# A change to a kernel

A Trainium2 kernel in raw Bass. Each change is traced through the code before it is run; then its result is given, and at the end why.

## The inputs

From the reference program:

~~~python
D_MODEL = 1024
BATCH = 1
SEQ = 512
DEPTH = 2
DEC_BATCH = 8
DEC_SEQ = 1
PAST_LEN = 512
PAGE_SIZE = 128
N_A_LAYERS = DEPTH // 2
N_B_LAYERS = DEPTH - N_A_LAYERS
SSM_EXPAND = 2
SSM_WIDTH = SSM_EXPAND * D_MODEL
SSM_GROUP = 16
SSM_GROUPS = SSM_WIDTH // SSM_GROUP
SSM_STATE = 64
SSM_CHUNK = 128
DT_MIN = 0.001
DT_MAX = 0.1
HEAD_DIM = 64
N_HEADS = D_MODEL // HEAD_DIM
ATTN_WIDTH = N_HEADS * HEAD_DIM
DILATION_GROUPS = ((128, 1), (512, 4), (2048, 16))
N_GROUPS = len(DILATION_GROUPS)
MAX_WINDOW = max(w for w, _ in DILATION_GROUPS)
ALIBI_MAX_EXP = 8.0
RMS_EPS = 1e-6
NEG_INF = -1e30
kernel_name = 'yoco_s5_dilated_alibi_step'
~~~

The reference program's inputs, by name, type and shape:

~~~text
x_prompt: float32 [1, 512, 1024]
x_sample: float32 [8, 1, 1024]
state_s5_re: float32 [1, 8, 128, 64]
state_s5_im: float32 [1, 8, 128, 64]
cache_kv: float32 [8, 512, 2, 16, 64]
a_norm_pre: float32 [1, 1024]
a_w_in: float32 [1, 1024, 4096]
a_lam_re: float32 [1, 128, 64]
a_lam_im: float32 [1, 128, 64]
a_log_dt: float32 [1, 128]
a_b_re: float32 [1, 128, 64, 16]
a_b_im: float32 [1, 128, 64, 16]
a_c_re: float32 [1, 128, 16, 64]
a_c_im: float32 [1, 128, 16, 64]
a_d: float32 [1, 2048]
a_w_glu: float32 [1, 2048, 4096]
a_b_glu: float32 [1, 4096]
a_w_out: float32 [1, 2048, 1024]
a_norm_post: float32 [1, 1024]
kv_norm: float32 [1024]
w_kv: float32 [1024, 2048]
b_norm_pre: float32 [1, 1024]
b_w_in: float32 [1, 1024, 4096]
b_w_out: float32 [1, 1024, 1024]
b_norm_post: float32 [1, 1024]
~~~

## The kernel

This version passes the check below. Parts that the changes do not touch are left out, as marked.

~~~python
import math
from contextlib import ExitStack
import concourse.bass as bass
from concourse import mybir
F32 = mybir.dt.float32
F32R = mybir.dt.float32r
ALU = mybir.AluOpType
ACT = mybir.ActivationFunctionType
AX_X = mybir.AxisListType.X
P = 128
D = 1024
DT = D // P
W2 = 2048
WT = W2 // P
SEQ = 512
NS = 8
TOK = SEQ + NS
# ... lines 18 to 20 left out
CH = 16
# ... lines 22 to 30 left out
V_APRE, V_APOST, V_KV, V_BPRE, V_BPOST, V_D, V_BGLU = 0, 8, 16, 24, 32, 40, 56
NVEC = 88
N_HEADS = 16
HD = 64
# ... lines 35 to 38 left out
        self.base = (nc.sbuf_base + 63) // 64 * 64
        self.end = nc.sbuf_usable_end
    def at(self, name, shape, offset, dtype=F32):
        size = 4
        for n in shape[1:]:
            size *= n
        size = (size + 31) // 32 * 32
        assert self.base + offset + size <= self.end, (name, offset, size, self.end - self.base)
        return self.nc.alloc_sbuf_tensor_at(name, shape, dtype, offset=self.base + offset), offset + size
class Dense:
    def __init__(self, nc, mem, name, units, first):
        def sem(x):
            return nc.alloc_semaphore(f"{name}_{x}")
        self.nc = nc
        self.mem = mem
        self.units = units
        self.first = first
# ... lines 56 to 59 left out
        self.acc_free = [sem("acc_free0"), sem("acc_free1")]
# ... lines 61 to 63 left out
    def split_hi(self, act, n, s, turn):
        act.wait_ge(self.landed[s], 16 * (turn + 1))
        act.wait_ge(self.unit_read, n + 1)
        act.activation(self.mem.wh[s][:, :, :], self.mem.raw[s][:, :, :], ACT.Copy).then_inc(self.hi_ready, 1)
    def split_lo(self, pool, n, s):
        pool.wait_ge(self.hi_ready, n + 1)
        pool.tensor_tensor(self.mem.wl[s][:, :, :], self.mem.raw[s][:, :, :],
                           self.mem.wh[s][:, :, :].bitcast(F32), ALU.subtract).then_inc(self.lo_ready, 1)
    def start(self, pe):
        pe.sem_inc(self.unit_read, 2)
        for a in range(2):
            pe.sem_inc(self.acc_free[a], 1)
    def load_first(self, sp, before=None, total=0):
        for n in range(2):
            if before:
                sp.wait_ge(before.lo_ready, total + n + 1)
            sp.dma_start(self.mem.raw[n][:, :, :], self.first[n]).then_inc(self.landed[n], 16)
# ... lines 81 to 83 left out
    def split_hi_first(self, act, before=None, total=0):
        for n in range(2):
            act.wait_ge(self.landed[n], 16)
            if before:
                act.wait_ge(before.unit_read, total + n + 1)
            act.activation(self.mem.wh[n][:, :, :], self.mem.raw[n][:, :, :], ACT.Copy).then_inc(self.hi_ready, 1)
    def split_lo_first(self, pool):
        pool.sem_inc(self.lo_ready, 2)
        for n in range(2):
            self.split_lo(pool, n, n)
    def wait_tile(self, eng, t):
        eng.wait_ge(self.unit_read, (t + 1) * self.units + 2)
# ... lines 96 to 98 left out
    def products(self, a, s, xh, xl, k0, first, last, wait_block=None):
        nc, mem = self.nc, self.mem
# ... lines 101 to 110 left out
    def first_tiles(self, pe, xh, xl, wait_block):
        nc, mem = self.nc, self.mem
        for a in range(2):
            pe.wait_ge(self.acc_free[a], 1)
        pe.wait_ge(self.lo_ready, 4)
        for k in range(8):
            wait_block(k)
            for a in range(2):
                for i, (w, x) in enumerate(((mem.wh, xh), (mem.wh, xl), (mem.wl, xh))):
                    for lo, hi in CUTS:
                        ins = nc.tensor.matmul(mem.acc[a][:, 256 + lo:256 + hi], w[a][:, k, :], x[:, k, lo:hi],
                                               start=k == 0 and i == 0, stop=k == 7 and i == 2)
                if k == 7:
                    ins.then_inc(self.unit_read, 1)
# ... lines 125 to 128 left out
    def tile(self, pe, t, a, turn, xh, xl):
        pe.wait_ge(self.acc_free[a], turn + 1)
# ... lines 131 to 133 left out
def columns(acc):
    return acc[:, 256:256 + TOK]
# ... lines 136 to 152 left out
def plan(nc):
    mem = Memory(nc)
    o = 0
    mem.ident, o = mem.at("ident", [P, P], o)
    mem.ones, o = mem.at("ones", [P, P], o)
    mem.vec, o = mem.at("vec", [P, NVEC], o)
    mem.cst, o = mem.at("cst", [P, 8], o)
    o = 2048
    mem.xT, o = mem.at("xT", [P, DT, TOK], o)
    mem.acth_at = o
    mem.acth, o = mem.at("act_hi", [P, WT, TOK], o, F32R)
    mem.actl_at = o
    mem.actl, o = mem.at("act_lo", [P, WT, TOK], o, F32R)
    mem.ring_at = o
    mem.raw, mem.wh, mem.wl = [], [], []
    for s in range(2):
        t, o = mem.at(f"raw{s}", [P, 8, P], o)
        mem.raw.append(t)
    for s in range(2):
        t, o = mem.at(f"w_hi{s}", [P, 8, P], o, F32R)
        mem.wh.append(t)
# ... lines 174 to 179 stand in the diff
    mem.XH, o = mem.at("XH", [P, 2, NP, YC], R)
    mem.Ct, o = mem.at("Ct", [P, 2, NP, CH], o)
    mem.apow, o = mem.at("apow", [P, L + 1, 2, NP], o)
    mem.kts, o = mem.at("kernel_rows", [P, WT, 2 * P - CH], o)
    mem.p3_at = o
    mem.Xs, o = mem.at("Xs", [P, 2, NP, NS], o)
    mem.scan_at = o
    mem.Bt, o = mem.at("Bt", [P, 2, NP, CH], o)
# ... lines 188 to 198 stand in the diff
    ldt, a = mem.at("ldt", [NP, 2], a)
    dtr, a = mem.at("dtr", [NP, 2], a)
# ... lines 201 to 204 left out
    acc, aux = mem.acc, mem.aux
    w_in = blocks(ten["a_w_in"][0, :, :])
    mem.u_proj = dn = Dense(nc, mem, "u_proj", 1, [w_in[:, :, cols(n)] for n in range(2)])
    with ExitStack() as ctx:
        def sem(x):
            return nc.alloc_semaphore(f"setup_{x}")
        x_in, v_in, c_in, h_in, l_in, b_in = (sem(x) for x in ("x_in", "vec_in", "c_in", "h0_in", "lam_in", "b_in"))
        masks = sem("masks")
# ... lines 213 to 220 stand in the diff
            for ri, name in enumerate(("a_lam_re", "a_lam_im")):
                sp.dma_start(lam[:, ri, :], ten[name][0, :, :].rearrange("(c e) p -> c (e p)", e=2)).then_inc(l_in, 16)
            sp.dma_start(ldt[:, :], ten["a_log_dt"][0, :].rearrange("(c e) -> c e", e=2)).then_inc(l_in, 16)
            xp = ten["x_prompt"][0, :, :].rearrange("(c j) d -> j c d", j=L)
# ... lines 225 to 248 stand in the diff
            pool.memset(mem.ident[:, :], 0.0).then_inc(masks, 1)
            pool.memset(mem.ones[:, :], 1.0)
# ... lines 251 to 253 left out
            pool.affine_select(out=mem.ident[:, :], in_=mem.ident[:, :], compare_op=ALU.not_equal, fill=1.0,
                               base=0, pattern=[[-1, P]], channel_multiplier=1).then_inc(masks, 1)
            dn.split_lo_first(pool)
        @block.tensor
        def _(pe):
            dn.start(pe)
            nm.start(pe)
            pe.wait_ge(masks, 3)
            pe.wait_ge(rows, 1)
# ... lines 263 to 268 stand in the diff
                    pe.wait_ge(x_moved, f - 1)
                for b in range(4):
# ... lines 271 to 284 stand in the diff
                for t in range(4):
                    ins = nc.tensor.transpose(aux[2 + r % 2][:, P * t:P * t + P], crow[:, r // 2, 4 * (r % 2) + t, :],
                                              mem.ident[:, :])
                ins.then_inc(full, 1)
            pe.wait_ge(h_in, 32)
            for ri in range(2):
                pe.wait_ge(free, 12 + ri)
                for s in range(NS):
                    ins = nc.tensor.transpose(aux[2 + ri][:, NP * s:NP * s + NP], h0row[:, ri, s, :], mem.ident[0:NP, 0:NP])
# ... lines 294 to 314 stand in the diff
            def link(ins):
                count[0] += 1
# ... lines 317 to 319 left out
            dtb = dtr[:, :].unsqueeze(2).broadcast_to([NP, 2, ST])
            for q in range(2):
# ... lines 322 to 327 stand in the diff
            magic = 1.5 * 2.0 ** 23
            parts = (6.28125, 0.0019340515136718750, 2 * math.pi - 6.28125 - 0.0019340515136718750)
# ... lines 330 to 339 left out
            v.sem_inc(a_in, 1)
# ... lines 341 to 356 left out
            link(v.tensor_tensor(dw[:, 14, :], dw[:, 14, :], dw[:, 15, :], ALU.subtract))
# ... lines 358 to 360 left out
            for n in (1, 2, 4):
# ... lines 362 to 365 left out
                v.tensor_tensor(tm[:, 1, 0:n, :], ai, bi, ALU.mult)
                v.tensor_tensor(tm[:, 2, 0:n, :], ar, bi, ALU.mult)
# ... lines 368 to 373 stand in the diff
                v.tensor_tensor(tm[:, 1, 0, :], ai, ci, ALU.mult)
                v.tensor_tensor(tm[:, 2, 0, :], ar, ci, ALU.mult)
# ... lines 376 to 394 stand in the diff
        def sem(x):
            return nc.alloc_semaphore(f"{name}_{x}")
        self.nc, self.mem, self.name = nc, mem, name
        self.sq = []
        self.tmp = []
        for s in range(2):
            t, at = mem.at(f"{name}_sq{s}", [P, TOK], at)
            self.sq.append(t)
        for s in range(2):
            t, at = mem.at(f"{name}_tmp{s}", [P, TOK], at)
            self.tmp.append(t)
        self.root, at = mem.at(f"{name}_root", [P, TOK], at)
        self.rstd, at = mem.at(f"{name}_rstd", [P, TOK], at)
        self.end = at
        self.squared, self.summed = sem("squared"), sem("summed")
        self.rooted, self.rstd_ready = sem("rooted"), sem("rstd_ready")
        self.scaled, self.act_hi, self.act_lo = sem("scaled"), sem("act_hi"), sem("act_lo")
    def start(self, pe):
        pe.sem_inc(self.summed, 2)
# ... lines 414 to 416 left out
    def add(self, pe, f, q, first=False, last=False):
# ... lines 418 to 422 left out
    def take_root(self, act):
        act.wait_ge(self.summed, DT + 2)
        for h, (lo, hi) in enumerate(CUTS):
            ins = act.activation(self.root[:, lo:hi], self.mem.aux[h][:, 0:hi - lo], ACT.Sqrt,
                                 scale=1.0 / D, bias=self.mem.cst[:, 0:1])
        ins.then_inc(self.rooted, 1)
    def invert(self, v):
        v.wait_ge(self.rooted, 1)
        v.reciprocal(self.rstd[:, :], self.root[:, :]).then_inc(self.rstd_ready, 1)
        v.wait_ge(self.rstd_ready, 1)
    def apply(self, v, gains, first, n0=0):
        mem = self.mem
        def low(f):
            v.wait_ge(self.act_hi, n0 + f + 1)
            v.tensor_tensor(mem.actl[:, first + f, :], self.tmp[f % 2][:, :],
                            mem.acth[:, first + f, :].bitcast(F32), ALU.subtract).then_inc(self.act_lo, 1)
        for f in range(DT):
            if f >= 2:
                v.wait_ge(self.act_lo, n0 + f - 1)
            v.scalar_tensor_tensor(self.tmp[f % 2][:, :], mem.xT[:, f, :], mem.vec[:, gains + f:gains + f + 1],
                                   self.rstd[:, :], ALU.mult, ALU.mult).then_inc(self.scaled, 1)
            if f >= 1:
                low(f - 1)
        low(DT - 1)
        v.wait_ge(self.act_lo, n0 + DT)
    def apply_tile(self, v, gains, first, f, n0):
        mem = self.mem
        v.scalar_tensor_tensor(self.tmp[f % 2][:, :], mem.xT[:, f, :], mem.vec[:, gains + f:gains + f + 1],
                               self.rstd[:, :], ALU.mult, ALU.mult).then_inc(self.scaled, 1)
        v.wait_ge(self.act_hi, n0 + f + 1)
        v.tensor_tensor(mem.actl[:, first + f, :], self.tmp[f % 2][:, :],
                        mem.acth[:, first + f, :].bitcast(F32), ALU.subtract).then_inc(self.act_lo, 1)
        v.wait_ge(self.act_lo, n0 + f + 1)
    def apply_tile_hi(self, act, first, f, n0):
        act.wait_ge(self.scaled, n0 + f + 1)
        act.activation(self.mem.acth[:, first + f, :], self.tmp[f % 2][:, :], ACT.Copy).then_inc(self.act_hi, 1)
    def apply_hi(self, act, first, n0=0):
        for f in range(DT):
            act.wait_ge(self.scaled, n0 + f + 1)
            act.activation(self.mem.acth[:, first + f, :], self.tmp[f % 2][:, :], ACT.Copy).then_inc(self.act_hi, 1)
NB = 8
# ... lines 464 to 476 left out
def states(nc, mem, ten, dram):
    U = []
# ... lines 479 to 482 left out
    ust = []
# ... lines 484 to 488 left out
    mem.a8, o = mem.at("a8_matrix", [P, 2, 2, NP], o)
# ... lines 490 to 492 left out
    terms, _ = mem.at("pair_terms", [P, 2, 2, BP, NC // 2], a - 4 * BP * L * CH)
    total, _ = mem.at("pair_sum", [P, 2, BP, NC // 2], a)
# ... lines 495 to 501 left out
    aux = mem.aux
# ... lines 503 to 505 left out
    with ExitStack() as ctx:
        def sem(x):
            return nc.alloc_semaphore(f"states_{x}")
        dn = mem.u_proj
        mem.z_proj = nxt = Dense(nc, mem, "z_proj", 1, [w[:, :, W2 + P * n:W2 + P * n + P] for n in range(2)])
        zeroed = sem("zeroed")
        u_copied, u_stored = sem("u_copied"), sem("u_stored")
# ... lines 513 to 521 left out
        def _(sp):
# ... lines 523 to 529 left out
            def store_and_gather(b, s, turn):
                for i in range(2):
                    sp.wait_ge(u_copied, 2 * b + i + 1)
                    sp.dma_start(su[cols(2 * b + i), :], ust[i][:, :]).then_inc(u_stored, 16)
                sp.wait_ge(u_stored, 32 * b + 64)
                sp.wait_ge(x_full, 4 * b + 4)
                sp.wait_ge(chunks_stored[s], 16 * turn + 16)
                for j in range(L):
                    sp.dma_start(U[s][CH * j:CH * j + CH, :, NS:XC], su_p[j, :, cols(b, BG), :]).then_inc(U_in[s], 16)
                sp.dma_start(U[s][0:CH, :, NS + C_FIRST:UC], su_s[:, cols(b, BG), :]).then_inc(U_in[s], 16)
                sp.dma_start(U[s][P - CH:P, :, 0:NS], su_s[:, cols(b, BG), :]).then_inc(U_in[s], 16)
            sp.sem_inc(u_stored, 32)
            for s in range(2):
                sp.sem_inc(chunks_stored[s], 16)
# ... lines 544 to 550 left out
            paired(sp, 2, NB, batch)
            nxt.load_first(sp, dn, WT)
            store_chunks(NB - 2, 0, NB // 2 - 1)
            store_and_gather(NB - 1, 1, NB // 2 - 1)
            store_chunks(NB - 1, 1, NB // 2 - 1)
            for s in range(2):
                sp.wait_ge(chunks_stored[s], 16 * (NB // 2) + 16)
        @block.gpsimd
        def _(pool):
            for s in range(2):
                pool.memset(U[s][:, :, :], 0.0).then_inc(zeroed, 1)
            pool.memset(cbd[:, :, :, :, :], 0.0).then_inc(zeroed, 1)
            pool.memset(mem.kts[:, :, P:2 * P - CH], 0.0)
            paired(pool, 2, WT, lambda n, q, h: dn.split_lo(pool, n, q))
# ... lines 565 to 576 stand in the diff
                    act.activation(tabT[:, 2 * r:2 * r + 2, :, :],
                                   aux[r % 2][:, :].rearrange("p (c z m) -> p c z m", c=2, z=2),
                                   ACT.Copy).then_inc(tr_free, 1)
            def copy_x(b):
                for r in range(4):
                    act.wait_ge(x_full, 4 * (b + 2) + r + 1)
                    x = aux[2 + r % 2][:, 0:4 * XC].rearrange("p (c z n) -> p c z n", c=2, z=2)
                    pair = bass.ds(b * BP + 2 * r, 2)
                    act.activation(mem.XH[:, :, pair, 1:NC + 1].rearrange("p z c n -> p c z n"), x[:, :, :, NS:XC], ACT.Copy)
                    act.activation(mem.Xs[:, :, pair, :].rearrange("p z c n -> p c z n"), x[:, :, :, 0:NS],
# ... lines 587 to 601 stand in the diff
            copy_x(NB - 1)
        @block.vector
        def _(v):
            v.sem_inc(mul_done, 1)
            v.memset(skip[:, 0:P - CH], 0.0)
            v.tensor_reduce(skip[:, P - CH:P], mem.ident[:, :].rearrange("p (g i) -> p i g", i=CH), AX_X,
# ... lines 608 to 614 left out
            def build(b, tab):
                def coef(z):
                    return mem.cb[:, :, z, cols(b, BP)].rearrange("p j c -> p c j").unsqueeze(3).broadcast_to([P, BP, L, CH])
                def inp(z):
                    return mem.Bt[:, z, cols(b, BP), :].unsqueeze(2).broadcast_to([P, BP, L, CH])
                for z in range(2):
# ... lines 621 to 624 left out
                    v.tensor_tensor(tab[:, :, z, :], t1[:, :, :, :].rearrange("p c j i -> p c (j i)"),
                                    t2[:, :, :, :].rearrange("p c j i -> p c (j i)"),
                                    ALU.subtract if z == 0 else ALU.add).then_inc(mul_done, 1)
                v.wait_ge(mul_done, 6 * b + 7)
                for e in range(2):
                    q = slice(64 * e, 64 * e + 64)
# ... lines 631 to 636 stand in the diff
                    ins = v.scalar_tensor_tensor(mem.kts[:, bass.ds(2 * b + t, 1), 0:P].rearrange("p o k -> p (o k)"), skip[:, :], mem.vec[:, bass.ds(V_D + 2 * b + t, 1)],
                                                 aux[2][:, P * t:P * t + P], ALU.mult, ALU.add)
                ins.then_inc(k_moved, 1)
            def batch(b, q, h, first=False):
# ... lines 641 to 650 stand in the diff
        @block.tensor
        def _(pe):
            pe.sem_inc(x_full, 8)
            pe.sem_inc(x_free, 2)
            pe.sem_inc(tr_free, 2)
# ... lines 656 to 699 left out
def c_table(mem, v, b, t1, t2, out, mul, n):
# ... lines 701 to 704 left out
    for z in range(2):
# ... lines 706 to 710 left out
        if z == 0:
            v.tensor_tensor(out[:, :, 0, :], a, d, ALU.subtract).then_inc(mul, 1)
        else:
            v.scalar_tensor_tensor(out[:, :, 1, :], a, -1.0, d, ALU.mult, ALU.subtract).then_inc(mul, 1)
    v.wait_ge(mul, 6 * n + 7)
def gate_and_scan(nc, mem, ten, dram):
    o = mem.scan_at
    zst = []
# ... lines 719 to 729 left out
    mem.C_early, a = mem.at("c_tab_early", [P, BP, 2, P], a)
    mem.terms, _ = mem.at("couple_terms", [P, 2, 2, BP, NC // 2], a)
    t1, a = mem.at("c_early_t1", [P, BP, L, CH], a)
    mem.total, _ = mem.at("couple_sum", [P, 2, BP, NC // 2], a)
    t2, a = mem.at("c_early_t2", [P, BP, L, CH], a)
    terms, total = mem.terms, mem.total
    a, mem.U_early = mem.actl_at + DT * TOK * 4, []
# ... lines 737 to 740 left out
    aux = mem.aux
    w = blocks(ten["a_w_in"][0, :, :])
    with ExitStack() as ctx:
        def sem(x):
            return nc.alloc_semaphore(f"scan_{x}")
        dn = mem.z_proj
        z_copied, u_early, mul = sem("z_copied"), sem("u_early"), sem("c_table")
# ... lines 748 to 752 left out
        def _(sp):
            for s in range(2):
                sp.sem_inc(z_stored[s], 16)
            def store(m, i):
                sp.wait_ge(z_copied, m + 1)
                sp.dma_start(dram["z"][cols(m), :], zst[i][:, :]).then_inc(z_stored[i], 16)
# ... lines 759 to 764 left out
            for i in range(2):
                store(WT - 2 + i, i)
            sp.wait_ge(s_free, 5)
            for z, (pn, sn) in enumerate((("p_re", "s_re"), ("p_im", "s_im"))):
# ... lines 769 to 772 left out
            for s in range(2):
                sp.wait_ge(z_stored[s], 16 * (WT // 2) + 16)
        @block.gpsimd
        def _(pool):
# ... lines 777 to 794 stand in the diff
                v.tensor_tensor(s1[:, z, :], mem.apow[:, L, z, :], mem.apow[:, L, z, :], ALU.mult)
            ins = v.tensor_tensor(s1[:, 2, :], mem.apow[:, L, 0, :], mem.apow[:, L, 1, :], ALU.mult)
            ins.then_inc(step, 1)
            couple(mem, v, mem.a8, NB - 1, 1, 2, terms, total, chain, 0)
# ... lines 799 to 802 left out
            for z in range(2):
                v.tensor_tensor(a16[:, z, z, :], s1[:, 0, :], s1[:, 1, :], ALU.subtract)
# ... lines 805 to 831 left out
            v.sem_inc(ended, 1)
            for b in range(NB // 2):
                couple(mem, v, mem.a8, b, 0, 1, terms, total, chain, b + 1)
            v.sem_inc(mul, 1)
# ... lines 836 to 843 left out
        def _(pe):
# ... lines 845 to 848 left out
            for r in range(5):
                if r == 4:
                    pe.wait_ge(s_free, 1)
                for q in range(4 * r, min(4 * r + 4, 18)):
                    ins = nc.tensor.transpose(aux[r % 4][0:NP, P * (q % 4):P * (q % 4) + P], flat[:, q, :], mem.ident[:, :])
                ins.then_inc(s_full, 1)
def outputs(nc, mem, ten, dram):
    o = mem.p3_at
    T, U, Yt, yt, C8 = [], [], [], [], []
    for s in range(2):
        for name, shape, l in (("toeplitz", [P, L, BG * CH], T), ("Uy", [P, BG, YC], U),
# ... lines 860 to 867 stand in the diff
    for s in range(2):
        t, o = mem.at(f"c_tab{s}", [P, BP, 2, P], o)
        C8.append(t)
    C8 = [mem.C_early] + [C8[b % 2] for b in range(1, NB)]
    U = mem.U_early + [U[b % 2] for b in range(2, NB)]
    w_glu = blocks(ten["a_w_glu"][0, :, :])
    mem.glu = nxt = Dense(nc, mem, "glu", 2, [w_glu[:, 8 * n:8 * n + 8, W2:W2 + P] for n in range(2)])
    assert o <= mem.rest
    acc, aux = mem.acc, mem.aux
    with ExitStack() as ctx:
        def sem(x):
            return nc.alloc_semaphore(f"outputs_{x}")
# ... lines 880 to 888 left out
        def _(sp):
# ... lines 890 to 893 left out
            sp.wait_ge(mul, 6 * (NB - 1) + 1)
# ... lines 895 to 900 left out
        def _(pe):
# ... lines 902 to 948 left out
            nxt.early_tile(pe, mem.acth, mem.actl, lambda k: pe.wait_ge(lo_r, k + 3))
        @block.scalar
        def _(act):
            def copy_t(m):
# ... lines 953 to 955 left out
                act.activation(T[m // 2 % 2][:, :, P * (m % 2):P * (m % 2) + P],
                               acc[0][:, :].rearrange("p (j k) -> p j k", j=L), ACT.Copy).then_inc(t_moved, 1)
            def copy_y(m):
                if m >= 2:
                    act.wait_ge(r_full, m - 1)
                for h in range(2):
                    act.wait_ge(y_full, 2 * m + h + 1)
                    act.activation(Yt[m % 2][:, :, :].rearrange("n j (c e o) -> n e j c o", e=2, o=CH)[:, h, :, :, :],
                                   aux[2 * (m % 2) + h][0:YC, :].rearrange("n (c j o) -> n j c o", c=4, j=L),
                                   ACT.Copy).then_inc(y_moved, 1)
            def gelu(m):
                act.wait_ge(r_full, m + 1)
                act.wait_ge(lo_r, m + 1)
                act.activation(yt[m % 2][:, :], columns(acc[1]), ACT.Gelu_apprx_tanh).then_inc(gel, 1)
                act.wait_ge(gel, m + 1)
                act.activation(mem.acth[:, m, :], yt[m % 2][:, :], ACT.Copy).then_inc(hi_r, 1)
# ... lines 972 to 981 left out
        def _(v):
            v.sem_inc(lo_r, 2)
            v.sem_inc(mul, 1)
            def build(b):
# ... lines 986 to 988 left out
                v.sem_inc(tab, 1)
                if b <= NB // 2:
                    couple(mem, v, mem.a8, b + 3, 0, 1, mem.terms, mem.total, chain, b - 1)
            def low(m):
                v.wait_ge(hi_r, m + 1)
                v.tensor_tensor(mem.actl[:, m, :], yt[m % 2][:, :], mem.acth[:, m, :].bitcast(F32),
                                ALU.subtract).then_inc(lo_r, 1)
            build(1)
            for b in range(1, NB):
                low(2 * b - 2)
                if b + 1 < NB:
                    build(b + 1)
                low(2 * b - 1)
            for m in range(WT - 2, WT):
                low(m)
def glu(nc, mem, ten, dram):
    o = mem.rest
# ... lines 1006 to 1014 stand in the diff
    with ExitStack() as ctx:
        def sem(x):
            return nc.alloc_semaphore(f"gate_{x}")
        dn = mem.glu
        w_out = blocks(ten["a_w_out"][0, :, :])
# ... lines 1020 to 1025 stand in the diff
        def _(sp):
            def tile(i, s, h, have=0):
                for a in range(have, 2):
                    for u in range(2):
                        at = bass.ds((i + WT) * P - a * W2, P)
                        dn.load(sp, 4 * i + 2 * a + u, u, w[:, 8 * u:8 * u + 8, at])
                sp.wait_ge(prod, i + 1)
                sp.dma_start(zt[s][:, :], dram["z"][cols(i), :]).then_inc(z_in[s], 16)
            sp.sem_inc(prod, 2)
            tile(0, 0, 0, 2)
            paired(sp, 1, WT, tile)
            nxt.load_first(sp, dn, 4 * WT)
# ... lines 1038 to 1043 left out
        def _(pe):
            paired(pe, 1, 2 * WT, lambda m, a, h: dn.tile(pe, m, a, h, mem.acth, mem.actl))
            nxt.start(pe)
            pe.wait_ge(dn.acc_free[0], WT + 1)
            nxt.early_tile(pe, mem.yh, mem.yl, lambda k: pe.wait_ge(lo_r, k + 3))
        @block.scalar
        def _(act):
            def high(i, s):
                act.wait_ge(prod, i + 3)
                act.activation(mem.yh[:, bass.ds(i, 1), :].rearrange("p o n -> p (o n)"), yt[s][:, :], ACT.Copy).then_inc(hi_r, 1)
            def tile(i, s, h, first=False):
                if not first:
                    dn.split_hi(act, 4 * i, 0, 2 * i)
                    dn.split_hi(act, 4 * i + 1, 1, 2 * i)
                    high(i - 1, 1 - s)
                dn.split_hi(act, 4 * i + 2, 0, 2 * i + 1)
                dn.wait_tile(act, 2 * i)
# ... lines 1061 to 1066 stand in the diff
            paired(act, 1, WT, tile)
            high(WT - 1, 1)
            nxt.split_hi_first(act, dn, 4 * WT)
# ... lines 1070 to 1084 stand in the diff
                                mem.yh[:, at, :].rearrange("p o n -> p (o n)").bitcast(F32), ALU.subtract).then_inc(lo_r, 1)
            v.sem_inc(lo_r, 2)
            paired(v, 0, WT, tile)
def residual(nc, mem, name, dn, ten_w, units, xh, xl, gains, o_at, norm_at, natural=False, next_norm=None,
             nxt=None):
    ot, _ = mem.at(f"{name}_o", [P, DT, TOK], o_at)
    w = blocks(ten_w)
    with ExitStack() as ctx:
        def sem(x):
            return nc.alloc_semaphore(f"{name}_{x}")
        nm = Norm(nc, mem, name + "_post", norm_at)
# ... lines 1096 to 1112 left out
        def _(act):
            def square(m, q, h):
                act.wait_ge(dn.acc_free[q], h + 2)
# ... lines 1116 to 1139 left out
        def _(pe):
# ... lines 1141 to 1152 left out
            if next_norm:
                next_norm.start(pe)
                pe.wait_ge(nm.rooted, 1)
# ... lines 1156 to 1158 left out
        def _(v):
            def tile(m, a, h):
                dn.wait_tile(v, m)
                x = ot[:, bass.ds(m, 1), :].rearrange("p o n -> p (o n)")
                if natural:
                    v.tensor_copy(x[:, 0:SEQ].rearrange("p (j c) -> p j c", j=L),
                                  columns(mem.acc[a])[:, 0:SEQ].rearrange("p (c j) -> p j c", j=L))
                    v.tensor_copy(x[:, SEQ:TOK], columns(mem.acc[a])[:, SEQ:TOK]).then_inc(dn.acc_free[a], 1)
                else:
                    v.tensor_copy(x, columns(mem.acc[a])).then_inc(dn.acc_free[a], 1)
            paired(v, 0, DT, tile)
            nm.invert(v)
            for f in range(DT):
                if f >= 2:
                    v.wait_ge(added, 2 * f - 2)
                v.scalar_tensor_tensor(nm.tmp[f % 2][:, :], ot[:, f, :], mem.vec[:, gains + f:gains + f + 1],
                                       nm.rstd[:, :], ALU.mult, ALU.mult).then_inc(added, 1)
                v.wait_ge(added, 2 * f + 1)
                v.tensor_tensor(mem.xT[:, f, :], mem.xT[:, f, :], nm.tmp[f % 2][:, :], ALU.add).then_inc(added, 1)
            v.wait_ge(added, 2 * DT)
def ssm_out(nc, mem, ten, dram):
    mem.kv_norm = Norm(nc, mem, "norm_kv", mem.glu_end + 6 * TOK * 4)
    wk = blocks(ten["w_kv"])
    mem.proj = Dense(nc, mem, "proj", 1, [wk[:, :, cols(n)] for n in range(2)])
# ... lines 1183 to 1195 left out
def mixer(nc, mem, ten, dram):
# ... lines 1197 to 1202 left out
    vT, qT, S, PT = [], [], [], []
# ... lines 1204 to 1207 left out
    knat, _ = mem.at("k_block", [P, 4, D], o)
# ... lines 1209 to 1248 left out
    for n, at in enumerate([x + half * i for i in range(4) for x in (mem.rest, k_end, k_end + 4 * half)] +
                           [s_at, s_at + half, q_at, q_at + half]):
# ... lines 1251 to 1261 left out
    ot, _ = mem.at("attn_out", [P, DT, TOK], mem.acth_at)
    kR, _ = mem.at("k_residue", [P, DT, TOK], mem.acth_at)
    zb, _ = mem.at("zb", [P, DT, TOK], mem.actl_at)
    mem.ylo, _ = mem.at("o_lo", [P, DT, TOK], mem.acth_at, F32R)
    mem.yhi, _ = mem.at("o_hi", [P, DT, TOK], mem.actl_at, F32R)
    acc, aux = mem.acc, mem.aux
# ... lines 1268 to 1272 left out
    mem.b_out = nxt = Dense(nc, mem, "b_out", 1, [w_out[:, :, cols(n)] for n in range(2)])
# ... lines 1274 to 1297 left out
    with ExitStack() as ctx:
        def sem(x):
            return nc.alloc_semaphore(f"mix_{x}")
        dn, nm = mem.proj, mem.kv_norm
# ... lines 1302 to 1308 left out
        gated, y_hi, y_lo = sem("gated"), sem("y_hi"), sem("y_lo")
# ... lines 1310 to 1312 left out
        c_in, v_in, vn_in = sem("d_constants_in"), [sem(f"v_in{s}") for s in range(NS)], sem("v_new_in")
# ... lines 1314 to 1320 left out
        def _(sp):
# ... lines 1322 to 1331 left out
            def tables():
                sp.wait_ge(nm.act_lo, 2 * DT)
# ... lines 1334 to 1352 left out
            def v_rows(n):
                s, z = divmod(n, 2)
                at = slice(0, SEQ - 3, 4) if z else slice(SEQ - P, SEQ)
                sp.dma_start(V[n][:, :], cache[s, at, 1, :]).then_inc(v_in[s], 16)
            def small_tables():
                sp.dma_start(drow[:, 0:P], const[:, 1328:1328 + P]).then_inc(c_in, 16)
                sp.dma_start(scol[:, :], const[:, 1328 + P:1331 + P]).then_inc(c_in, 16)
                sp.dma_start(pick[:, :], const[:, 1331 + P:1331 + P + NS]).then_inc(c_in, 16)
# ... lines 1361 to 1387 left out
            sp.dma_start(vnew[:, :], ten["s_kv"][:, SEQ - 1, 1, :, :].rearrange("s h d -> s (h d)")).then_inc(vn_in, 16)
            for n in range(9, 12):
                v_rows(n)
            for n in range(2):
                sp.wait_ge(dn.lo_ready, TILES + n + 1)
                sp.dma_start(mem.raw[n][:, :, :], nxt.first[n]).then_inc(nxt.landed[n], 16)
# ... lines 1394 to 1415 left out
        def _(pe):
# ... lines 1417 to 1436 left out
            def scores(n):
                f, _, r, _ = unit(n)
                if n == 0:
                    pe.wait_ge(dn.acc_free[1], DT + 1)
# ... lines 1441 to 1485 left out
            def value_rows(part):
# ... lines 1487 to 1491 left out
                for s in range(4 * part, 4 * part + 4):
                    pe.wait_ge(v_in[s], 32)
# ... lines 1494 to 1517 left out
            def turn_new_kv():
                pe.wait_ge(kv_ready, 2 * DT)
                nc.tensor.transpose(aux[3][:, 0:P], kvs[:, :, :, :].rearrange("p z f s -> p (z f s)"),
                                    mem.ident[:, :]).then_inc(smp_full, 1)
# ... lines 1522 to 1541 left out
            dn.first_tiles(pe, *xk, lambda k: pe.wait_ge(nm.act_lo, k + 1))
# ... lines 1543 to 1547 left out
            pe.wait_ge(nm.act_lo, 2 * DT)
# ... lines 1549 to 1747 left out
        def _(act):
# ... lines 1749 to 1775 left out
            def q_tile(t):
# ... lines 1777 to 1788 left out
                act.activation(by_residue(qT[f % 2][:, g, :]),
                               x[:, 0:SEQ].rearrange("p (j r c) -> p j r c", j=2, r=4), ACT.Copy,
                               scale=HD ** -0.5).then_inc(q_ready, 1)
# ... lines 1792 to 1814 left out
            def high(f):
                act.wait_ge(gated, f + 1)
                act.activation(mem.yhi[:, f, 0:SEQ], ot[:, f, 0:SEQ], ACT.Copy).then_inc(y_hi, 1)
# ... lines 1818 to 1871 left out
def write_y(nc, mem, ten, dram):
    yo, o = mem.at("y_rows", [P, 4, D], mem.acth_at)
    ys, o = mem.at("y_sample_rows", [NS, D], o)
    acc = mem.acc
    with ExitStack() as ctx:
        def sem(x):
            return nc.alloc_semaphore(f"write_{x}")
        full, moved_a, moved_v, stored = sem("transposed"), sem("moved_act"), sem("moved_dve"), sem("stored")
# ... lines 1880 to 1922 left out
def trunk(nc, ten, phases=99):
    mem = plan(nc)
# ... lines 1925 to 1929 left out
    with ExitStack() as ctx:
        mem.acc = [ctx.enter_context(nc.psum_tensor(f"acc{a}", [P, 1024], F32)) for a in range(2)]
        mem.aux = [ctx.enter_context(nc.psum_tensor(f"aux{a}", [P, 512], F32)) for a in range(4)]
        mem.cache_moved = nc.alloc_semaphore("cache_moved")
# ... lines 1934 to 1943 left out
    at = 4 * (n % 32)[:, None, None] + np.arange(4)[None, :, None]
# ... lines 1945 to 1960 left out
    arrays, ten = {}, {}
# ... lines 1962 to 1964 left out
        ten[name] = nc.dram_tensor(name, a.shape, mybir.dt.from_np(a.dtype), kind="ExternalInput").ap()
    arrays["constants"] = constants(np)
    ten["constants"] = nc.dram_tensor("constants", arrays["constants"].shape, F32, kind="ExternalInput").ap()
    for name, shape in OUTS:
        ten[name] = nc.dram_tensor(name, shape, F32, kind="ExternalOutput").ap()
# ... lines 1970 to 1972 left out
~~~

## The check

Each version is built for the chip and then run in the instruction-level simulator with its race detector on. The run must end, and the outputs must be finite and agree with the reference within bounds. A version can fail by a data race, a semaphore race, a deadlock, NaN or inf, wrong values, a read of memory that it has not written, or a refusal by the build. The simulator fills memory that was never written with NaN and refuses most reads of bytes that still belong to an earlier tile.

## Change 1, to the kernel above

~~~diff
--- before.py
+++ after.py
@@ -174,6 +174,7 @@
         t, o = mem.at(f"w_lo{s}", [P, 8, P], o, F32R)
         mem.wl.append(t)
     mem.rest = o
+    mem.x_rstd, _ = mem.at("x_rstd", [P, TOK], (mem.end - mem.base) // 32 * 32 - TOK * 4)
     return mem
 def setup(nc, mem, ten, dram):
     R = mem.rest
@@ -188,11 +189,12 @@
     mem.cb, o = mem.at("cb", [P, L, 2, NP], o)
     mem.p1_at = o
     a = mem.acth_at
-    xtok, a = mem.at("xtok", [P, SEQ // P, D], a)
+    xtok, _ = mem.at("xtok", [P, SEQ // P, D], mem.p3_at - 4 * WT * (2 * P - CH))
     crow, a = mem.at("crow", [P, 2, 8, P], mem.acth_at + DT * TOK * 4)
     h0row, a = mem.at("h0row", [NP, 2, NS, P], a)
     assert a <= mem.actl_at
     mem.norm_a = nm = Norm(nc, mem, "norm_a", mem.actl_at + DT * TOK * 4)
+    nm.rstd = mem.x_rstd
     xsam, a = mem.at("xsam", [NS, D], nm.end)
     vrow, a = mem.at("vrow", [NVEC, P], mem.p1_at)
     lam, a = mem.at("lam", [NP, 2, P], a)
@@ -213,8 +215,14 @@
         full, free = sem("transposed"), sem("moved")
         rows = sem("rows")
         dve = sem("dve_chain")
+        v_full = sem("vec_transposed")
         dt_ready, l_full, x_moved = sem("dt_ready"), sem("lam_transposed"), sem("x_moved")
         a_in, a_out = sem("act_ask"), sem("act_done")
+        def load_c(eng, ri, blocks_of):
+            c = ten[("a_c_re", "a_c_im")[ri]][0, :, :, :].rearrange("(c e) o p -> e c o p", e=2)
+            for t in blocks_of:
+                for e in range(2):
+                    eng.dma_start(crow[:, ri, t, 64 * e:64 * e + 64], c[e, 8 * t:8 * t + 8, :, :]).then_inc(c_in, 16)
         block = ctx.enter_context(nc.Block())
         @block.sync
         def _(sp):
@@ -225,24 +233,14 @@
             for j in range(L):
                 sp.dma_start(xtok[64 * (j % 2):64 * (j % 2) + 64, j // 2, :], xp[j]).then_inc(x_in, 16)
             sp.dma_start(xsam[:, :], ten["x_sample"][:, 0, :]).then_inc(x_in, 16)
-            at = 0
-            for name in ("a_norm_pre", "a_norm_post", "kv_norm", "b_norm_pre", "b_norm_post", "a_d", "a_b_glu"):
-                v = ten[name] if name == "kv_norm" else ten[name][0, :]
-                n = v.shape[0] // P
-                sp.dma_start(vrow[at:at + n, :], v.rearrange("(f p) -> f p", p=P)).then_inc(v_in, 16)
-                at += n
             dn.load_first(sp)
-            for ri, name in enumerate(("a_c_re", "a_c_im")):
-                c = ten[name][0, :, :, :].rearrange("(c e) o p -> e c o p", e=2)
-                for t in range(8):
-                    for e in range(2):
-                        sp.dma_start(crow[:, ri, t, 64 * e:64 * e + 64], c[e, 8 * t:8 * t + 8, :, :]).then_inc(c_in, 16)
-            for ri, name in enumerate(("state_s5_re", "state_s5_im")):
-                sp.dma_start(h0row[:, ri, :, :], ten[name][0, :, :, :].rearrange("s (c e) p -> c s (e p)", e=2)).then_inc(h_in, 16)
             for ri, name in enumerate(("a_b_re", "a_b_im")):
                 b = ten[name][0, :, :, :].rearrange("(c e) p i -> e p c i", e=2)
                 for e in range(2):
                     sp.dma_start(mem.Bt[64 * e:64 * e + 64, ri, :, :], b[e]).then_inc(b_in, 16)
+            load_c(sp, 0, range(8))
+            for ri, name in enumerate(("state_s5_re", "state_s5_im")):
+                sp.dma_start(h0row[:, ri, :, :], ten[name][0, :, :, :].rearrange("s (c e) p -> c s (e p)", e=2)).then_inc(h_in, 16)
             sp.wait_ge(b_in, 64)
         @block.gpsimd
         def _(pool):
@@ -263,6 +261,8 @@
             for q in range(4):
                 ins = nc.tensor.transpose(aux[2][:, NP * q:NP * q + NP], lrow[:, q, :], mem.ident[0:NP, 0:NP])
             ins.then_inc(l_full, 1)
+            pe.wait_ge(v_in, 16 * 7)
+            nc.tensor.transpose(aux[3][:, 0:NVEC], vrow[:, :], mem.ident[0:NVEC, 0:NVEC]).then_inc(v_full, 1)
             pe.wait_ge(x_in, 16 * 9)
             for f in range(DT):
                 if f >= 2:
@@ -271,14 +271,12 @@
                     nc.tensor.transpose(acc[f % 2][:, P * b:P * b + P], xtok[:, b, P * f:P * f + P], mem.ident[:, :])
                 nc.tensor.transpose(acc[f % 2][:, SEQ:SEQ + NS], xsam[:, P * f:P * f + P],
                                     mem.ident[0:NS, 0:NS]).then_inc(full, 1)
-            pe.wait_ge(v_in, 16 * 7)
-            nc.tensor.transpose(aux[3][:, 0:NVEC], vrow[:, :], mem.ident[0:NVEC, 0:NVEC]).then_inc(full, 1)
+            pe.wait_ge(x_moved, DT)
+            dn.first_tiles(pe, mem.acth, mem.actl, lambda k: pe.wait_ge(nm.act_lo, k + 1))
+            pe.wait_ge(free, 9)
             for f in range(DT):
                 nm.add(pe, f, f % 2, f == 0, f == DT - 1)
-            pe.wait_ge(x_moved, DT)
-            dn.first_tiles(pe, mem.acth, mem.actl, lambda k: pe.wait_ge(nm.act_lo, k + 1))
             pe.wait_ge(c_in, 16 * 32)
-            pe.wait_ge(free, 9)
             for r in range(4):
                 if r >= 2:
                     pe.wait_ge(free, 8 + r)
@@ -294,21 +292,36 @@
                 ins.then_inc(full, 1)
         @block.scalar
         def _(act):
+            at = 0
+            for name in ("a_norm_pre", "a_norm_post", "kv_norm", "b_norm_pre", "b_norm_post", "a_d", "a_b_glu"):
+                v = ten[name] if name == "kv_norm" else ten[name][0, :]
+                n = v.shape[0] // P
+                act.dma_start(vrow[at:at + n, :], v.rearrange("(f p) -> f p", p=P)).then_inc(v_in, 16)
+                at += n
             act.wait_ge(l_in, 48)
             act.activation(dtr[:, :], ldt[:, :], ACT.Exp).then_inc(dt_ready, 1)
             act.wait_ge(a_in, 1)
             act.activation(dw[:, 0, :], ls[:, 0, :], ACT.Exp).then_inc(a_out, 1)
             act.wait_ge(a_in, 2)
             act.activation(dw[:, 5:7, :], dw[:, 3:5, :], ACT.Sin).then_inc(a_out, 1)
+            load_c(act, 1, range(4))
+            def high(f):
+                act.wait_ge(x_moved, f + 1)
+                act.activation(mem.acth[:, f, :], mem.xT[:, f, :], ACT.Copy,
+                               scale=mem.vec[:, V_APRE + f:V_APRE + f + 1]).then_inc(nm.act_hi, 1)
+            act.wait_ge(free, 9)
             for f in range(DT):
                 act.wait_ge(full, f + 1)
                 act.activation(mem.xT[:, f, :], acc[f % 2][:, 0:TOK], ACT.Copy).then_inc(x_moved, 1)
+                if f >= 1:
+                    high(f - 1)
+                if f == 4:
+                    dn.split_hi_first(act)
+            high(DT - 1)
             for f in range(DT):
-                act.wait_ge(x_moved, f + 1)
                 nm.square(act, f, f % 2, mem.xT[:, f, :])
+            load_c(act, 1, range(4, 8))
             nm.take_root(act)
-            dn.split_hi_first(act)
-            nm.apply_hi(act, 0)
         @block.vector
         def _(v):
             count = [0]
@@ -322,6 +335,9 @@
                 v.tensor_tensor(lrow[:, q, :].rearrange("c (e p) -> c e p", e=2),
                                 lam[:, q, :].rearrange("c (e p) -> c e p", e=2), dtb, ALU.mult)
             v.tensor_copy(lrow[:, 2:4, :], lam[:, :, :]).then_inc(rows, 1)
+            v.sem_inc(free, 8)
+            v.wait_ge(v_full, 1)
+            v.tensor_copy(mem.vec[:, :], aux[3][:, 0:NVEC]).then_inc(free, 1)
             v.wait_ge(l_full, 1)
             link(v.tensor_copy(ls[:, :, :], aux[2][:, 0:4 * NP].rearrange("p (q c) -> p q c", q=4)))
             v.sem_inc(a_in, 1)
@@ -368,6 +384,11 @@
                 link(v.tensor_tensor(tm[:, 3, 0:n, :], ai, br, ALU.mult))
                 v.tensor_tensor(mem.apow[:, n + 1:2 * n + 1, 0, :], tm[:, 0, 0:n, :], tm[:, 1, 0:n, :], ALU.subtract)
                 link(v.tensor_tensor(mem.apow[:, n + 1:2 * n + 1, 1, :], tm[:, 2, 0:n, :], tm[:, 3, 0:n, :], ALU.add))
+            v.wait_ge(free, 9)
+            for f in range(DT):
+                v.wait_ge(nm.act_hi, f + 1)
+                v.scalar_tensor_tensor(mem.actl[:, f, :], mem.xT[:, f, :], mem.vec[:, V_APRE + f:V_APRE + f + 1],
+                                       mem.acth[:, f, :].bitcast(F32), ALU.mult, ALU.subtract).then_inc(nm.act_lo, 1)
             for j in range(L):
                 ar, ai = mem.apow[:, L - 1 - j, 0, :], mem.apow[:, L - 1 - j, 1, :]
                 v.tensor_tensor(tm[:, 0, 0, :], ar, cr, ALU.mult)
@@ -376,19 +397,13 @@
                 link(v.tensor_tensor(tm[:, 3, 0, :], ai, cr, ALU.mult))
                 v.tensor_tensor(mem.cb[:, j, 0, :], tm[:, 0, 0, :], tm[:, 1, 0, :], ALU.subtract)
                 link(v.tensor_tensor(mem.cb[:, j, 1, :], tm[:, 2, 0, :], tm[:, 3, 0, :], ALU.add))
-            v.sem_inc(free, 8)
-            v.wait_ge(full, 9)
-            v.tensor_copy(mem.vec[:, :], aux[3][:, 0:NVEC]).then_inc(free, 1)
-            v.wait_ge(free, 9)
-            v.wait_ge(x_moved, DT)
             nm.invert(v)
-            nm.apply(v, V_APRE, 0)
             for r in range(4):
-                v.wait_ge(full, 10 + r)
+                v.wait_ge(full, 9 + r)
                 pairs = slice(NP // 2 * (r % 2), NP // 2 * (r % 2) + NP // 2)
                 v.tensor_copy(mem.Ct[:, r // 2, pairs, :], aux[2 + r % 2][:, :].rearrange("p (c o) -> p c o", o=CH)).then_inc(free, 1)
             for ri in range(2):
-                v.wait_ge(full, 14 + ri)
+                v.wait_ge(full, 13 + ri)
                 v.tensor_copy(mem.XH[:, ri, :, C_FIRST:C_LAST], aux[2 + ri][:, :].rearrange("p (s c) -> p c s", s=NS))
 class Norm:
     def __init__(self, nc, mem, name, at):
@@ -565,12 +580,6 @@
             nxt.split_lo_first(pool)
         @block.scalar
         def _(act):
-            def copy_u(m, i, b):
-                dn.wait_tile(act, m)
-                act.wait_ge(u_stored, 32 * b + 32)
-                act.activation(ust[i][:, :], columns(mem.acc[i]), ACT.Copy).then_inc(u_copied, 1)
-                act.wait_ge(u_copied, m + 1)
-                act.sem_inc(dn.acc_free[i], 1)
             def copy_tab(b):
                 for r in range(4):
                     act.wait_ge(tr_full, 4 * b + r + 1)
@@ -587,15 +596,12 @@
                                    ACT.Copy).then_inc(x_free, 1)
             def batch(b, q, h, first=False):
                 for i in range(2):
-                    copy_u(2 * b - 2 + i, i, b - 1)
                     dn.split_hi(act, 2 * b + i, i, b)
                 if not first:
                     copy_x(b - 2)
                 copy_tab(b - 1)
             batch(1, 1, 0, True)
             paired(act, 2, NB, batch)
-            for i in range(2):
-                copy_u(WT - 2 + i, i, NB - 1)
             nxt.split_hi_first(act, dn, WT)
             copy_x(NB - 2)
             copy_tab(NB - 1)
@@ -631,6 +637,12 @@
                     v.tensor_copy(cbd[q, :, 0, e, :], mem.Ct[q, 0, cols(b, BP), :])
                     ins = v.tensor_scalar(cbd[q, :, 1, e, :], mem.Ct[q, 1, cols(b, BP), :], -1.0, None, ALU.mult)
                 ins.then_inc(tab_ready, 1)
+            def scale_u(m, i, b):
+                dn.wait_tile(v, m)
+                v.wait_ge(u_stored, 32 * b + 32)
+                v.tensor_tensor(ust[i][:, :], columns(mem.acc[i]), mem.x_rstd[:, :], ALU.mult).then_inc(u_copied, 1)
+                v.wait_ge(u_copied, m + 1)
+                v.sem_inc(dn.acc_free[i], 1)
             def copy_k(b):
                 v.wait_ge(k_full, b + 1)
                 for t in range(2):
@@ -641,10 +653,15 @@
                 if not first:
                     v.wait_ge(tr_full, 4 * b - 4)
                 build(b, tab[q])
+                if not (first and b == 0):
+                    for i in range(2):
+                        scale_u(2 * b + i, i, b)
                 copy_k(b)
                 if not (first and b == 0):
                     v.wait_ge(x_free, 4 * b + 2)
                     couple(mem, v, mem.a8, b - 1, 1, 2, terms, total, paired_up, b - 1)
+            for i in range(2):
+                scale_u(i, i, 0)
             for b in range(2):
                 batch(b, b, 0, True)
             paired(v, 2, NB, batch)
@@ -777,18 +794,18 @@
             paired(pool, 2, WT, lambda n, q, h: dn.split_lo(pool, n, q))
         @block.scalar
         def _(act):
-            def silu(m, i, h):
+            def copy_z(m, i, h):
                 dn.wait_tile(act, m)
                 act.wait_ge(z_stored[i], 16 * h + 16)
-                act.activation(zst[i][:, :], columns(mem.acc[i]), ACT.Silu).then_inc(z_copied, 1)
+                act.activation(zst[i][:, :], columns(mem.acc[i]), ACT.Copy).then_inc(z_copied, 1)
                 act.wait_ge(z_copied, m + 1)
                 act.sem_inc(dn.acc_free[i], 1)
             def tile(m, i, h):
-                silu(m - 2, i, h - 1)
+                copy_z(m - 2, i, h - 1)
                 dn.split_hi(act, m, i, h)
             paired(act, 2, WT, tile)
             for i in range(2):
-                silu(WT - 2 + i, i, WT // 2 - 1)
+                copy_z(WT - 2 + i, i, WT // 2 - 1)
         @block.vector
         def _(v):
             for z in range(2):
@@ -860,8 +877,8 @@
                                ("y_chunks", [YC, L, P], Yt)):
             t, o = mem.at(f"{name}{s}", shape, o)
             l.append(t)
-    yt.append(mem.at("y_gelu0", [P, TOK], o)[0])
-    yt.append(mem.at("y_gelu1", [P, TOK], mem.actl_at + (WT - 1) * TOK * 4)[0])
+    for s in range(2):
+        yt.append(mem.at(f"y_gelu{s}", [P, TOK], mem.actl_at + (WT - 2 + s) * TOK * 4)[0])
     o = mem.ring_at
     t1, o = mem.at("c_t1", [P, BP, L, CH], o)
     t2, o = mem.at("c_t2", [P, BP, L, CH], o)
@@ -1006,9 +1023,9 @@
     mem.yh, o = mem.at("y_hi", [P, WT, TOK], o, F32R)
     mem.yl, o = mem.at("y_lo", [P, WT, TOK], o, F32R)
     mem.glu_end = o
-    sg, zt, yt = [], [], []
+    sg, zt, yt, sz = [], [], [], []
     for s in range(2):
-        for name, l in (("sig", sg), ("z_in", zt), ("y_f32", yt)):
+        for name, l in (("sig", sg), ("z_in", zt), ("y_f32", yt), ("z_sig", sz)):
             t, o = mem.at(f"{name}{s}", [P, TOK], o)
             l.append(t)
     w = blocks(ten["a_w_glu"][0, :, :])
@@ -1020,6 +1037,7 @@
         mem.a_out = nxt = Dense(nc, mem, "a_out", 2, [w_out[:, 8 * n:8 * n + 8, 0:P] for n in range(2)])
         z_in = [sem("z_in0"), sem("z_in1")]
         gated, prod = sem("gated"), sem("product")
+        z_scaled, z_sig = sem("z_scaled"), sem("z_sigmoid")
         hi_r, lo_r = sem("hi_ready"), sem("lo_ready")
         block = ctx.enter_context(nc.Block())
         @block.sync
@@ -1061,6 +1079,8 @@
                 act.wait_ge(gated, i)
                 act.activation(sg[s][:, :], columns(mem.acc[0]), ACT.Sigmoid,
                                bias=mem.vec[:, bass.ds(V_BGLU + WT + i, 1)]).then_inc(dn.acc_free[0], 1)
+                act.wait_ge(z_scaled, i + 1)
+                act.activation(sz[s][:, :], zt[s][:, :], ACT.Sigmoid).then_inc(z_sig, 1)
                 dn.split_hi(act, 4 * i + 3, 1, 2 * i + 1)
             act.sem_inc(gated, 1)
             tile(0, 0, 0, True)
@@ -1070,15 +1090,19 @@
         @block.vector
         def _(v):
             def tile(i, s, h):
+                v.wait_ge(z_in[s], 16 * h + 16)
+                v.tensor_tensor(zt[s][:, :], zt[s][:, :], mem.x_rstd[:, :], ALU.mult).then_inc(z_scaled, 1)
                 dn.wait_tile(v, 2 * i + 1)
                 v.wait_ge(dn.acc_free[0], i + 2)
                 v.scalar_tensor_tensor(sg[s][:, :], columns(mem.acc[1]), mem.vec[:, bass.ds(V_BGLU + i, 1)],
                                        sg[s][:, :], ALU.add, ALU.mult).then_inc(dn.acc_free[1], 1)
                 v.wait_ge(dn.acc_free[1], i + 2)
-                v.sem_inc(gated, 1)
-                v.wait_ge(z_in[s], 16 * h + 16)
+                v.wait_ge(z_scaled, i + 1)
+                v.tensor_tensor(sg[s][:, :], sg[s][:, :], zt[s][:, :], ALU.mult).then_inc(gated, 1)
+                v.wait_ge(gated, i + 2)
+                v.wait_ge(z_sig, i + 1)
                 v.wait_ge(lo_r, i + 1)
-                v.tensor_tensor(yt[s][:, :], sg[s][:, :], zt[s][:, :], ALU.mult).then_inc(prod, 1)
+                v.tensor_tensor(yt[s][:, :], sg[s][:, :], sz[s][:, :], ALU.mult).then_inc(prod, 1)
                 v.wait_ge(hi_r, i + 1)
                 at = bass.ds(i, 1)
                 v.tensor_tensor(mem.yl[:, at, :].rearrange("p o n -> p (o n)"), yt[s][:, :],
~~~

### Trace

1. Hunks in order.
- plan: new `x_rstd`, 2080 B at the top of SBUF.
- setup: `xtok` moves from `acth_at` to the base of `kernel_rows`; `nm.rstd` is `x_rstd`; new semaphore `v_full`; helper `load_c`. The vector DMAs move to the ACT queue, and `a_c_im` goes to ACT in two halves.
- setup PE: vec transpose moves before the x transposes, `first_tiles` before `nm.add`.
- setup ACT: new `high`, `split_hi_first` at f == 4, squares last.
- setup DVE: vec copy early, direct `actl` writes, `nm.apply` gone, `full` waits lowered by 1.
- states: `copy_u` (ACT) becomes `scale_u` (DVE), times `x_rstd`.
- gate_and_scan: Silu becomes Copy.
- outputs: both `y_gelu` sit in `actl` slots 14 and 15.
- glu: new `sz`, `z_scaled`, `z_sig`; `gated` now comes from a product.

2. Space. xT ends at 2048+16640 = 18688, acth at 51968, actl at 85248, and the ring of 24576 B ends at 109824 = `rest`. With NP = 64 and YC near 73, XH ends at 147200, Ct at 155392, apow at 160000, kts at 175360 = `p3_at`. `xtok` starts at p3_at − 15360 = 160000, exactly after apow, and ends at 176384, inside Xs. Bt begins at 179456. kts and Xs are written only in later phases. No live overlap.

3. crow starts at slot 8 of acth; crow and h0row take 16384 of 16640 B, so the assert holds. Norm is 6·2080 = 12480, and xsam ends at 16576 of 16640 in upper actl. The early writes of `acth[0..7]` and `actl[0..7]` touch none of these, and xtok is no longer under them.

4. Does `x_rstd` survive to glu? Outputs: 2·(8192+4672+4096) = 33920 over p3_at gives 209280. The old y_gelu0 would have ended at 211360; it is now gone from there. glu: 109824+66560+8·2080 = 193024. The usable end is not printed; with about 208 KiB, `x_rstd` begins near 210900 at the highest. The temporaries of states and the place of `a8_matrix` are in left-out lines and cannot be summed.

5. Setup counts. `full` is 8 after x, then 9..12 for Ct and 13, 14 for h0. DVE waits 9+r and 13+ri. Match. `free`: 8 by `sem_inc`, 9 after vec, 10..13 after Ct; PE waits 9, then 10 and 11, then 12 and 13. Match. `c_in`: 16 DMAs on SP, 8+8 on ACT, full total 512 waited. `v_in`: 7 DMAs, 112 waited.

6. `free` ≥ 9 now comes before the DVE read of aux[2] into `ls`. Can PE's Ct transpose overwrite aux[2] early? PE first runs `first_tiles`, waiting `act_lo` up to 8. DVE posts those after the `link` chain that follows the ls copy, and the chain includes ACT answering `a_in`. The overwrite is ordered.

7. Setup progress. ACT issues v_in DMAs, Exp, and the asks; DVE does rows, waits `v_full`, then ls. PE gets rows, v_in, transposes. No cycle. ACT's x loop: f=0 waits full 1; f=2 on PE waits x_moved 1; f=7 waits full 8. `high(f-1)` waits x_moved f. At f == 4, `split_hi_first` waits only on landed DMAs. `first_tiles` wants lo_ready 4 = 2+2, reached through Pool. The squares need PE's adds, which follow `first_tiles`; its needs are all posted by then. `x_moved` ≥ 8 frees both acc before matmuls write them.

8. Operands. `high` reads gain after ACT waited free 9. DVE waits free 9 and act_hi f+1, which follows x_moved f+1, so xT, vec and acth are complete. ScalarE takes a `[128,1]` scale per the Trainium skill's page on activation LUTs. `(xT*gain) - acth` is the correct low part. `invert` writes `x_rstd` after `rooted`, and the next phase reads it behind its completion wait.

9. Maths. The norm factor is per token column, so it commutes with the weight product. u is multiplied before its DRAM store; z after its load. z·rstd·sigmoid(z·rstd) is silu of the old z. Column order is that of xT throughout.

10. scale_u. Tiles 0 and 1 run first: unit_read is 4, waits 3 and 4; u_stored 32 from `sem_inc`. Batch 0 skips it, batch 1 does 2 and 3, batch 7 does 14 and 15: sixteen in all. u_copied waits m+1 are met. SP's store for b waits 2b+1 and 2b+2.

11. Is there a cycle in states? DVE batch b waits tr_full 4b−4, then tile 2b+i, then k_full b+1, then x_free 4b+2, meaning copy_x(b−1), which ACT does in its batch b+1 after split_hi(2b+2+i). That split needs PE tile 2b+i, whose acc was freed by scale_u(2b−2+i) in DVE batch b−1. For b=1: copy_x(0) needs tile 2+i, freed by scale_u(0), scale_u(1). For b=7, copy_x(6) follows `nxt.split_hi_first`, which needs unit_read 17 and 18, tiles 14 and 15. The printed waits point backward. PE's order inside a batch is left out; a PE wait on copy_k(b) before tile 2b+i would close a loop.

12. outputs. gelu(m) waits lo_r m+1, so yt of m−2 was consumed. low(14) subtracts in place in slot 14, its own address; low(15) likewise. gelu(14) is yt0's last write, so actl[14] is not clobbered. U_early ends near slot 12.5, below slot 14. PE's early tile waits `lo_r` k+3 before it reads slot k.

13. glu, tile i. `sg[s]` is read by the yt product after `gated`; can Sigmoid i overwrite it? ACT's `high(i-1)` waits prod i+2, i.e. products 0..i−1, before that Sigmoid. That closes it, and covers `sz[s]` as well. SP reloads zt[s] after prod i+1, product i−2, which waited both `gated` and `z_sig`.

14. glu progress. ACT waits z_scaled i+1 before split_hi(4i+3). DVE posts it before waiting tile 2i+1, needing only z_in and the end of tile i−1; that end needs hi_r i, from high(i−1), earlier in ACT's tile i. i=0: gated is 1 then 2, wait 2. i=15: wait 17. No cycle.

15. Weighing. No printed line gives a fault. The riskiest accesses are `x_rstd` under unseen temporaries and the reuse of sg in glu; the latter is closed by `act.wait_ge(prod, i + 3)` in `high`, the former only in part, by the move of y_gelu0. The forecast is a pass.

Verdict before the run: it passes the check (chance of passing: 77 in 100).

### Result

The version passed the check. It also gave the right result on a Trainium2 chip.

## Why change 1 passed

A near version failed with a data race:

~~~text
RaceCondition: Single-core race (core 0)
READ(xtok_70) without proper synchronization with prior op WRITE(act_hi_54) which is Activation instruction #21, but this READ is only synchronized with Activation instructions through #19.
Prior Instruction I-404 : ACT Activation wait:S[setup_x_moved]>=1 out=[dt.float32r@act_hi_54_set:[[8320, 128], [1, 520]]] in=[dt.float32@xT_53_set:[[4160, 128], [1, 520]], 0, dt.float32@vec_51_set:[[88, 128], [1, 1]], 0] func=ActivationFunctionType.Copy  update:S[norm_a_act_hi]++1
[cut]
~~~

From that version to this one:

~~~diff
--- before.py
+++ after.py
@@ -190,5 +190,5 @@
     mem.p1_at = o
     a = mem.acth_at
-    xtok, a = mem.at("xtok", [P, SEQ // P, D], a)
+    xtok, _ = mem.at("xtok", [P, SEQ // P, D], mem.p3_at - 4 * WT * (2 * P - CH))
     crow, a = mem.at("crow", [P, 2, 8, P], mem.acth_at + DT * TOK * 4)
     h0row, a = mem.at("h0row", [NP, 2, NS, P], a)
~~~

The early split could most easily have broken at `xtok`. ACT's `high(f - 1)` now writes `mem.acth` inside the x loop, while PE is still transposing later columns of `xtok`. PE's only gate there is `pe.wait_ge(x_moved, f - 1)`, which at f = 2 and 3 does not cover `high(0)`.

In the near version `xtok` began at `mem.acth_at`. `high(0)` fills the first 2080 B per partition, and the f = 2 transposes read bytes 1024 to 1535 of `xtok` block 0. The message names exactly this write, `act_hi` waiting on `setup_x_moved` >= 1, against a read of `xtok` ordered only through Activation #19. The reader is likely f = 2: its wait covers copy 0, two ACT compute instructions before `high(0)`. The rule, that a read and a write of the same bytes need an ordering, comes from the message.

The line that keeps it right is the new address, `mem.p3_at - 4 * WT * (2 * P - CH)`. `xtok` then takes 16384 B over the 15360 B of `kernel_rows` and the first 1024 B of `Xs`. Both are written only in the later states phase, and `Bt`, loaded by DMA during setup, starts 4096 B past `p3_at`. The old order was safe because `apply_hi` ran after all eight x copies and the norm.

The trace in hindsight. The forecast was right. Steps 2 and 3 decided it: `xtok` ends 1024 B into `Xs`, short of `Bt`, and "xtok is no longer under them" is the fact the near version's race confirms. The trace did not spell out which PE read the move protects, and step 15 ranked `x_rstd` and `sg` as riskier. Recounted, a phrase of step 7 is false, without effect on the verdict: it has ACT issue the asks, but DVE posts them with `v.sem_inc(a_in, 1)` and ACT answers. The absolute offsets in steps 2, 4 and 12 rest on left-out constants such as `NP`, `YC` and `L`, and step 11 left PE's order in the states phase open. The pass settles, for this build and run, the doubts about the place of `x_rstd` and about a cycle in states.

To carry over. When a write is moved earlier into a loop that still reads an input buffer, check whether the two buffers share bytes and whether the write waits for those reads. If it does not, add that wait or make the addresses disjoint, from each other and from every buffer live in that phase.
